# A change to a kernel

A Trainium2 kernel in Tile for eight cores. Each change is traced through the code before it is run; then its result is given, and at the end why.

## The inputs

From the reference program:

~~~python
D_MODEL = 1024
BATCH = 1
SEQ = 512
DEPTH = 1
CHUNK = 64
N_META = 16
HEAD_DIM = 64
N_Q_HEADS = 8
N_KV_HEADS = 2
Q_PER_KV = N_Q_HEADS // N_KV_HEADS
ATTN_WIDTH = N_Q_HEADS * HEAD_DIM
KV_WIDTH = N_KV_HEADS * HEAD_DIM
WINDOW = 128
WINDOW_CHUNKS = WINDOW // CHUNK
LRU_WIDTH = D_MODEL // 2
LRU_BLOCKS = 8
LRU_BLOCK = LRU_WIDTH // LRU_BLOCKS
CONV_WIDTH = 4
LRU_C = 8.0
MIX_WIDTH = ATTN_WIDTH + LRU_WIDTH
IN_WIDTH = ATTN_WIDTH + 2 * KV_WIDTH + 2 * LRU_WIDTH
D_FF = 2816
EPS = 1e-6
ATTN_SCALE = HEAD_DIM ** -0.5
NEG_INF = -1e30
kernel_name = "hymba_rglru_swa_sink_macaron"
_drawn_inputs = setup_float32
def setup_float32(seed: int = 0) -> dict:
    key = jax.random.key(0)
    ks = jax.random.split(key, 26)
    f32 = jnp.float32
    def nrm(k, shape, scale):
        return jax.random.normal(k, shape, f32) * scale
    def gain(k, shape):
        return 1.0 + 0.05 * jax.random.normal(k, shape, f32)
    a0 = jax.random.uniform(ks[14], (DEPTH, LRU_WIDTH), f32, minval=0.9, maxval=0.999)
    sig = a0 ** (1.0 / LRU_C)
    lru_lambda = jnp.log(sig) - jnp.log1p(-sig)
    return {
        "x": nrm(ks[0], (BATCH, SEQ, D_MODEL), 1.0),
        "meta_tokens": nrm(ks[1], (N_META, D_MODEL), 1.0),
        "ffn1_norm": gain(ks[2], (DEPTH, D_MODEL)),
        "ffn1_w_gate": nrm(ks[3], (DEPTH, D_MODEL, D_FF), D_MODEL ** -0.5),
        "ffn1_w_up": nrm(ks[4], (DEPTH, D_MODEL, D_FF), D_MODEL ** -0.5),
        "ffn1_w_down": nrm(ks[5], (DEPTH, D_FF, D_MODEL), D_FF ** -0.5),
        "mix_norm": gain(ks[6], (DEPTH, D_MODEL)),
        "w_in": nrm(ks[7], (DEPTH, D_MODEL, IN_WIDTH), D_MODEL ** -0.5),
        "attn_sinks": nrm(ks[8], (DEPTH, N_Q_HEADS), 1.0),
        "conv_w": nrm(ks[9], (DEPTH, CONV_WIDTH, LRU_WIDTH), CONV_WIDTH ** -0.5),
        "conv_b": nrm(ks[10], (DEPTH, LRU_WIDTH), 0.02),
        "lru_wa": nrm(ks[11], (DEPTH, LRU_BLOCKS, LRU_BLOCK, LRU_BLOCK), LRU_BLOCK ** -0.5),
        "lru_ba": nrm(ks[12], (DEPTH, LRU_BLOCKS, LRU_BLOCK), 0.02),
        "lru_wx": nrm(ks[13], (DEPTH, LRU_BLOCKS, LRU_BLOCK, LRU_BLOCK), LRU_BLOCK ** -0.5),
        "lru_bx": nrm(ks[15], (DEPTH, LRU_BLOCKS, LRU_BLOCK), 0.02),
        "lru_lambda": lru_lambda,
        "attn_out_norm": gain(ks[16], (DEPTH, ATTN_WIDTH)),
        "lru_out_norm": gain(ks[17], (DEPTH, LRU_WIDTH)),
        "w_out": nrm(ks[18], (DEPTH, MIX_WIDTH, D_MODEL), MIX_WIDTH ** -0.5),
        "ffn2_norm": gain(ks[19], (DEPTH, D_MODEL)),
        "ffn2_w_gate": nrm(ks[20], (DEPTH, D_MODEL, D_FF), D_MODEL ** -0.5),
        "ffn2_w_up": nrm(ks[21], (DEPTH, D_MODEL, D_FF), D_MODEL ** -0.5),
        "ffn2_w_down": nrm(ks[22], (DEPTH, D_FF, D_MODEL), D_FF ** -0.5),
        "final_norm": gain(ks[23], (D_MODEL,)),
    }
def setup_float32(seed=0):
    import zlib
    import numpy as np
    out = dict(_drawn_inputs(seed))
    spreads = {}
    factors = {'attn_sinks': 8.0, 'lru_ba': 8.0, 'lru_bx': 8.0, 'ffn2_norm': 3.917}
    for name, (base, spread) in spreads.items():
        noise = np.random.default_rng([zlib.crc32(name.encode()), seed]).standard_normal(out[name].shape)
        drawn = base * np.exp(spread * noise) if base else spread * noise
        out[name] = __import__('jax').numpy.asarray(drawn.astype(out[name].dtype))
    for name, factor in factors.items():
        out[name] = (out[name] * factor).astype(out[name].dtype)
    return out
def setup_inputs():
    return {k: jnp.asarray(v).astype(jnp.bfloat16) for k, v in setup_float32(0).items()}
~~~

## The kernel

This version passes the check below. Parts that the changes do not touch are left out, as marked.

~~~python
import math
from concourse import mybir
import concourse.bass as bass
from concourse.libnrt import PhysicalAddress
from concourse.masks import make_identity
from concourse.kernels.custom_comms.operand import DstId, remote_transfer
from concourse.replica_groups import get_dma_mask_from_physical, logical_to_physical_core_id
BF = mybir.dt.bfloat16
F = mybir.dt.float32
A = mybir.AluOpType
AF = mybir.ActivationFunctionType
AX = mybir.AxisListType
G8 = [list(range(8))]
EPS = 1e-6
FS = (128, 128, 96)
HW = (272, 256)
LN_EXP = "natural_log_exp_and_others"
EXP_TANH = "exp_and_others"
RSQRT = "abs_reciprocal_sqrt_and_small"
def input_shard_spec():
    C = ("core_a", "core_b", "hbm")
    return {
        "ffn1_w_gate": (None, None, C),
        "ffn1_w_up": (None, None, C),
        "ffn1_w_down": (None, C, None),
        "ffn2_w_gate": (None, None, C),
        "ffn2_w_up": (None, None, C),
        "ffn2_w_down": (None, C, None),
    }
def kernel(tc, ins, outs):
    nc = tc.nc
    out = outs[0]
    V, S, P, T, Q = nc.vector, nc.scalar, nc.gpsimd, nc.tensor, nc.sync
    x, meta = ins["x"], ins["meta_tokens"]
    with tc.sbuf_pool(name="sb", bufs=1) as sb, \
# ... lines 36 to 38 left out
        with tc.manual_schedule():
            def bank(name, dt=F, n=512):
                return pp.tile([128, n], dt, name=name, tag="b")
            def dep(a, b, why="order"):
                tc.add_manual_dep(a.ins, b.ins.name, mybir.DependencyInfo(mybir.DependencyClass.Sync, mybir.DependencyReason.DATA), reason=why)
            bigs = []
            def big(out_, in_, after=None):
                i = Q.dma_start(out=out_, in_=in_)
                if len(bigs) >= 3:
                    dep(i, bigs[-3])
                if after is not None:
                    dep(i, after)
                bigs.append(i)
                return i
            S.preload_act_table(AF.Silu)
            zer = sb.tile([128, 180], BF, name="zer")
            V.memset(zer[:], 0.0)
            ones = sb.tile([128, 128], BF, name="ones")
            V.memset(ones[:], 1.0)
            hA_ = ph.tile([128, 512], F, name="hA", tag="hA")
            hB_ = ph.tile([128, 512], F, name="hB", tag="hB")
            hT = [t[:, 0:332].rearrange("p (c r) -> p c r", c=4) for t in (hA_, hB_)]
            def hcol(c):
                return hT[c // 4][:, c % 4, :]
            def warm2(n):
                t = bank("wm")
                for _ in range(n):
                    T.matmul(t[:, 0:180], ones[:], zer[:], start=True, stop=True)
            def warm(n, fresh=False, after=None):
                for k in range(n):
                    m = T.matmul(hA_[:, 332:512], ones[:], zer[:], start=fresh, stop=fresh, skip_group_check=True)
                    if after is not None and k == 0:
                        dep(m, after)
            xn = [sb.tile([128, 2, 1024], BF, name=f"xn{i}", tag=f"u{i}") for i in range(2)]
            xb = {3: xn[0][:, 0, :], 2: xn[0][:, 1, :], 1: xn[1][:, 0, :], 0: xn[1][:, 1, :]}
            xv = x[0, :, :].rearrange("(s b t) d -> b s t d", s=8, b=4)
            mn = sb.tile([16, 1024], BF, name="mn")
            par = sb.tile([52, 128], BF, name="par")
            wg1 = sb.tile([128, 8, 352], BF, name="wg1", tag="wg")
            wu1 = sb.tile([128, 8, 352], BF, name="wu1", tag="wu")
            wd1 = sb.tile([128, 3, 1024], BF, name="wd1", tag="wd1")
# ... lines 80 to 91 left out
            ident = sb.tile([128, 128], BF, name="ident")
            make_identity(nc, ident[:])
            epst = sb.tile([128, 1], F, name="epst")
            V.memset(epst[:], EPS)
            ssx = sb.tile([128, 5], F, name="ssx")
            V.memset(ssx[:], 0.0)
            nhalf = sb.tile([128, 5], F, name="nhalf")
            V.memset(nhalf[:], -0.5)
            tiny = sb.tile([128, 1], F, name="tiny")
            V.memset(tiny[:], 0.25 * (1.0 + 1.2e-7))
            den = sb.tile([128, 4], F, name="den")
            ssf = sb.tile([128, 5], BF, name="ssf")
            sel16 = sb.tile([128, 16], BF, name="sel16")
            self_ = sb.tile([128, 16], F, name="self_")
            V.tensor_reduce(out=self_[:], in_=ident[:].rearrange("p (r m) -> p m r", r=8), axis=AX.X, op=A.add)
            V.tensor_scalar(out=sel16[:], in0=self_[:], scalar1=0.5, scalar2=None, op0=A.mult)
            selB = sb.tile([128, 2, 32], BF, name="selB")
# ... lines 109 to 111 left out
            gsel = sb.tile([128, 4, 32], BF, name="gsel")
            gself = sb.tile([128, 32], F, name="gself")
            V.tensor_reduce(out=gself[:], in_=ident[:].rearrange("p (q m) -> p m q", q=4), axis=AX.X, op=A.add)
            V.tensor_copy(out=gsel[:], in_=gself[:].unsqueeze(1).to_broadcast([128, 4, 32]))
            id2 = sb.tile([128, 64], BF, name="id2")
            V.tensor_tensor(out=id2[:], in0=ident[:, 0:64], in1=ident[:, 64:128], op=A.add)
            sel3 = sb.tile([24, 3], BF, name="sel3")
            sel3f = sb.tile([24, 3], F, name="sel3f")
            V.tensor_reduce(out=sel3f[:], in_=ident[0:24, 0:24].rearrange("p (r m) -> p m r", r=8), axis=AX.X, op=A.add)
            V.tensor_scalar(out=sel3[:], in0=sel3f[:], scalar1=0.5, scalar2=None, op0=A.mult)
            ind = sb.tile([4, 332], BF, name="ind")
            V.tensor_copy(out=ind[:].rearrange("p (b r) -> p b r", b=4), in_=ident[0:4, 0:4].unsqueeze(2).to_broadcast([4, 4, 83]))
            V.memset(den[:], 0.0)
            mtab = sb.tile([128, 8], BF, name="mtab")
            V.memset(mtab[:], 0.0)
            V.memset(mtab[:, 0:1], -1e30 / 128)
            mrow = sb.tile([128, 128], BF, name="mrow")
# ... lines 129 to 131 left out
            xl = sb.tile([120, 1024], BF, name="xl")
            P.memset(xl[64:96, :], 0.0)
            qb = sb.tile([128, 4, 128], BF, name="qb")
            P.memset(qb[:], 0.0)
            oA = [sb.tile([128, 1024], BF, name=f"oA{i}") for i in range(4)]
            xt = sb.tile([128, 4, 86], BF, name="xt")
            P.memset(xt[:, :, 0:3], 0.0)
            b0 = sb.tile([128, 4, 64], F, name="b0")
            P.memset(b0[:], 0.0)
            d0 = sb.tile([128, 4, 9], F, name="d0")
# ... lines 142 to 149 left out
            rx = sb.tile([128, 5], F, name="rx")
            xnT = sb.tile([128, 8, 528], BF, name="xnT")
            g1 = sb.tile([128, 8], F, name="g1")
            def sumsq(col, src, n, eng):
                junk = wk.tile([128, 1024], BF, name="junk", bufs=2)
                if eng is S:
                    S.activation(out=junk[0:n], in_=src, func=AF.Square, accum_out=ssx[0:n, col:col + 1])
                else:
                    V.scalar_tensor_tensor(out=junk[0:n], in0=src, scalar=1.0, in1=src, op0=A.mult, op1=A.mult,
                                           accum_out=ssx[0:n, col:col + 1])
            def rstd(c0, c1):
                P.tensor_scalar(out=rx[:, c0:c1], in0=ssx[:, c0:c1], scalar1=1.0 / 1024, scalar2=EPS, op0=A.mult, op1=A.add)
                P.tensor_tensor(out=rx[:, c0:c1], in0=rx[:, c0:c1], in1=nhalf[:, c0:c1], op=A.pow)
            rbc = sb.tile([128, 528], F, name="rbc")
            def diag(col, n):
                dg = wk.tile([128, 128], BF, name="dg", bufs=5)
                V.tensor_scalar(out=dg[0:n, 0:n], in0=ident[0:n, 0:n], scalar1=rx[0:n, col:col + 1], scalar2=None, op0=A.mult)
                return dg
            def bcast(c0, c1, dgs):
                t = bank("rbc")
                for n, (a0, m, dg) in enumerate(dgs):
                    T.matmul(t[:, a0 - c0:a0 - c0 + m], ones[0:m, :], dg[0:m, 0:m], start=(n == 0), stop=(n == len(dgs) - 1),
                             skip_group_check=True)
                S.copy(out=rbc[:, c0:c1], in_=t[:, 0:c1 - c0])
            def xmm(b):
                ts = []
                for h in range(2):
                    t = bank("xt")
                    for c in range(4):
                        T.matmul(t[:, 128 * c:128 * c + 128], xb[b][:, 512 * h + 128 * c:512 * h + 128 * c + 128], ident[:],
                                 start=(c == 0), stop=(c == 3))
                    ts.append(t)
                return ts
            def xev(b, ts, h, eng):
                c0 = 16 + 128 * (3 - b)
                t = ts[h]
                if eng is V:
                    V.tensor_tensor(out=xnT[:, 4 * h:4 * h + 4, c0:c0 + 128], in0=t[:].rearrange("p (c r) -> p c r", c=4),
                                    in1=g1[:, 4 * h:4 * h + 4].unsqueeze(2).to_broadcast([128, 4, 128]), op=A.mult)
                else:
                    for c in range(4):
                        S.activation(out=xnT[:, 4 * h + c, c0:c0 + 128], in_=t[:, 128 * c:128 * c + 128], func=AF.Copy,
                                     scale=g1[:, 4 * h + c:4 * h + c + 1])
# ... lines 193 to 210 left out
            msel = sb.tile([128, 1], F, name="msel")
            V.tensor_copy(out=msel[:], in_=mtab[:, bass.ds(pid, 1)])
            V.tensor_scalar(out=mrow[:], in0=mrow[:], scalar1=msel[:], scalar2=None, op0=A.mult)
            rsel = sb.tile([120, 83], BF, name="rsel")
# ... lines 215 to 220 left out
            wqs = [sb.tile([128, 4, 512], BF, name=f"wqs{i}", tag=f"u{i}") for i in range(2)]
            wr = sb.tile([128, 8, 1280], BF, name="wr", tag="wr")
# ... lines 223 to 232 left out
            cb = sb.tile([4, 128], BF, name="cb")
            ba = sb.tile([4, 128], BF, name="ba")
            bx = sb.tile([4, 128], BF, name="bx")
# ... lines 236 to 238 left out
            act1 = sb.tile([128, 3, 528], BF, name="act1")
            actm = sb.tile([128, 3, 40], BF, name="actm")
            pm = sb.tile([40, 1024], BF, name="pm")
            pb = [sb.tile([128, 1024], BF, name=f"pb{b}", tag=f"pb{b}") for b in range(4)]
            rm = sb.tile([128, 1024], BF, name="rm")
            rh = sb.tile([24, 1024], BF, name="rh")
            rb = [sb.tile([128, 1024], BF, name=f"rb{b}", tag=f"rb{b}") for b in range(4)]
            rb0 = [sb.tile([128, 512], BF, name=f"rc0{h}", tag=f"rc0{h}") for h in range(2)]
            pb0 = [sb.tile([128, 512], BF, name=f"pc0{h}", tag=f"pc0{h}") for h in range(2)]
            def mm_half(w_, ts, mv, width):
                for k in range(8):
                    for f in range(3):
                        n = FS[f]
                        T.matmul(ts[f][0:n, 0:width], w_[:, k, 128 * f:128 * f + n], mv(k), start=(k == 0), stop=(k == 7),
                                 skip_group_check=True)
            def gsilu(f, gs, c0, width):
                n = FS[f]
                sg = wk.tile([128, 384], F, name="sg2", bufs=6)
                V.tensor_tensor(out=sg[0:n, 0:width], in0=gs[f][0:n, 0:width], in1=rbc[0:n, c0:c0 + width], op=A.mult)
                S.activation(out=sg[0:n, 0:width], in_=sg[0:n, 0:width], func=AF.Silu)
                return sg
            def glu(f, sg, us, dst, width):
                n = FS[f]
                V.tensor_tensor(out=dst, in0=us[f][0:n, 0:width], in1=sg[0:n, 0:width], op=A.mult)
            def rcopy(e, dst, src, rs):
                if rs is None:
                    return V.tensor_copy(out=dst, in_=src) if e is V else S.copy(out=dst, in_=src)
                if e is V:
                    return V.tensor_scalar(out=dst, in0=src, scalar1=rs, scalar2=None, op0=A.mult)
                return S.activation(out=dst, in_=src, func=AF.Copy, scale=rs)
            def down(act_ap, wd, m, dst, rs=None, fo=(0, 1, 2), mid=None):
                for c0, c1, e in ((0, 512, V), (512, 1024, S)):
                    t = bank("dn")
                    for i, f in enumerate(fo):
                        n = FS[f]
                        T.matmul(t[0:m, 0:c1 - c0], act_ap(f)[0:n], wd[0:n, f, c0:c1], start=(i == 0), stop=(i == 2))
                    if mid is not None and e is V:
                        mid()
                    rcopy(e, dst[0:m, c0:c1], t[0:m, 0:c1 - c0], rs)
            def down_mm(act_ap, wd, c0, c1):
                t = bank("dn")
                for f in range(3):
                    n = FS[f]
                    T.matmul(t[:, 0:c1 - c0], act_ap(f)[0:n], wd[0:n, f, c0:c1], start=(f == 0), stop=(f == 2))
                return t
            def mmf(w_, t, f, mv, width):
                n = FS[f]
                for k in range(8):
                    T.matmul(t[0:n, 0:width], w_[:, k, 128 * f:128 * f + n], mv(k), start=(k == 0), stop=(k == 7))
# ... lines 288 to 291 left out
            dgc = sb.tile([128, 16, 128], BF, name="dgc")
            us = []
            sgs = [gsilu(f, gs, 0, 272) for f in range(3)]
            def glu0(f):
                n = FS[f]
                glu(f, sgs[f], us, act1[0:n, f, 0:272], 272)
                V.tensor_tensor(out=actm[0:n, f, 0:16], in0=act1[0:n, f, 0:16], in1=rbc[0:n, 0:16], op=A.mult)
                V.tensor_tensor(out=actm[0:n, f, 16:40].rearrange("p (s j) -> p s j", s=8),
                                in0=act1[0:n, f, 0:128].rearrange("p (s t) -> p s t", s=8)[:, :, 13:16],
                                in1=rbc[0:n, 0:128].rearrange("p (s t) -> p s t", s=8)[:, :, 13:16], op=A.mult)
# ... lines 302 to 316 left out
            par_sb = sb.tile([128, 52], F, name="par_sb")
# ... lines 318 to 324 left out
            wab = sb.tile([128, 4, 128], BF, name="wab")
            wxb = sb.tile([128, 4, 128], BF, name="wxb")
# ... lines 327 to 331 left out
            def dgcp(i0, i1):
                for i in range(i0, i1):
                    P.tensor_scalar(out=dgc[:, i, :], in0=ident[:], scalar1=par_sb[:, 32 + i:33 + i], scalar2=None, op0=A.mult)
            def wload(w_, nm_):
                wv = ins[nm_][0].rearrange("(b h) i j -> h i b j", h=2)
                for h in range(2):
                    P.dma_start(out=w_[64 * h:64 * h + 64, :, 64 * h:64 * h + 64], in_=wv[h])
# ... lines 339 to 341 left out
            wq = [sb.tile([128, 4, 512], BF, name=f"wq{i}", tag=f"w{i}") for i in range(2)]
            def fold_win(k):
                V.tensor_scalar(out=wr[:, k, :], in0=wr[:, k, :], scalar1=gmix[:, k:k + 1], scalar2=None, op0=A.mult)
            gm8 = sb.tile([128, 8], F, name="gm8")
            V.tensor_scalar(out=gm8[:], in0=gmix, scalar1=0.125, scalar2=None, op0=A.mult)
            def fold_wq(k, e=V):
                if e is S:
                    S.activation(out=wq[k // 4][:, k % 4, :].rearrange("p (j h d) -> p j h d", j=4, h=2),
                                 in_=wqs[k // 4][:, k % 4, :].rearrange("p (h j d) -> p j h d", h=2, j=4),
                                 func=AF.Copy, scale=gm8[:, k:k + 1])
                    return
                V.tensor_scalar(out=wq[k // 4][:, k % 4, :].rearrange("p (j h d) -> p j h d", j=4, h=2),
                                in0=wqs[k // 4][:, k % 4, :].rearrange("p (h j d) -> p j h d", h=2, j=4),
                                scalar1=gmix[:, k:k + 1], scalar2=0.125, op0=A.mult, op1=A.mult)
            wo = sb.tile([128, 8, 1024], BF, name="wo")
            def fold_wo(k, e=V):
                g_ = ga[:, k:k + 1] if k < 4 else gl[:, k - 4:k - 3]
                if e is S:
                    return S.activation(out=wo[:, k, :], in_=wo[:, k, :], func=AF.Copy, scale=g_)
                V.tensor_scalar(out=wo[:, k, :], in0=wo[:, k, :], scalar1=g_, scalar2=None, op0=A.mult)
            for k in range(2):
                fold_win(k)
            with tc.collective(replica_groups=G8, shared_outs=[rm[:], rh[:]] + [r[:] for r in rb[1:] + rb0], sems=7) as cc:
                def send1(b):
                    i2 = cc.remote_dma_broadcast_einops(rb[b][:], pb[b][:], remote_sem=cc.sems[2 + b], rearrange="R (S p) f -> S (R p) f")
                    cc.wait_inc(cc.sems[2 + b], i2, acquire=[rb[b][:]])
                def blk(b):
                    return lambda f: act1[:, f, 16 + 128 * (3 - b):144 + 128 * (3 - b)]
                def hsum(b):
                    for c in range(8):
                        src = rb[b][:, 128 * c:128 * c + 128] if b else rb0[c // 4][:, 128 * (c % 4):128 * (c % 4) + 128]
                        T.matmul(hcol(c)[:, 16 * b:16 * b + 16], src, sel16[:],
                                 start=False, stop=(b == 0 and c % 4 == 3), skip_group_check=True)
# ... lines 375 to 411 left out
                sp = sb.tile([128, 4], F, name="sp")
                spm = sb.tile([128, 4], F, name="spm")
# ... lines 414 to 420 left out
                wg2 = sb.tile([128, 8, 352], BF, name="wg2", tag="wg")
                wu2 = sb.tile([128, 8, 352], BF, name="wu2", tag="wu")
                wd2 = sb.tile([128, 3, 1024], BF, name="wd2", tag="wd2")
                w2 = [(w_, ins[nm_][0].rearrange("(k p) f -> p k f", p=128)) for w_, nm_ in ((wg2, "ffn2_w_gate"), (wu2, "ffn2_w_up"))]
                wov = [ins["w_out"][0, 256 * h:256 * h + 256, :].rearrange("(k p) f -> p k f", p=64) for h in range(2)]
                def load_wo(i, h, after=None):
                    big(wo[64 * h:64 * h + 64, 2 * i:2 * i + 2, :], wov[h][:, 2 * i:2 * i + 2, :], after=after)
                load_wo(0, 0)
# ... lines 429 to 440 left out
                for c0, c1, e in ((0, 256, V), (256, 512, S), (512, 768, V), (768, 896, S), (896, 1024, V)):
                    tb = down_mm(blk(0), wd1, c0, c1)
                    ev0 = rcopy(e, pb0[c0 // 512][:, c0 % 512:c0 % 512 + c1 - c0], tb[:, 0:c1 - c0], rx[:, 4:5])
                S.preload_act_table_set(RSQRT)
                for k in range(5, 8):
                    fold_wq(k)
# ... lines 447 to 464 left out
                snk_b = sb.tile([128, 4], BF, name="snk_b")
                for h in range(2):
                    P.dma_start(out=snk_b[64 * h:64 * h + 64, :], in_=ins["attn_sinks"][0, 4 * h:4 * h + 4].partition_broadcast(64))
                gfin = sb.tile([128, 256], BF, name="gfin")
                for q in range(4):
                    P.dma_start(out=gfin[32 * q:32 * q + 32, :], in_=ins["final_norm"][256 * q:256 * q + 256].partition_broadcast(32))
            hb = sb.tile([128, 8, 83], BF, name="hb")
            sq = sb.tile([128, 8, 83], BF, name="sq")
            V.tensor_copy(out=hb[:, 0:4, :], in_=hT[0])
            S.copy(out=hb[:, 4:8, :], in_=hT[1])
            V.tensor_tensor(out=sq[:, 0:4, :], in0=hb[:, 0:4, :], in1=hb[:, 0:4, :], op=A.mult)
            S.activation(out=sq[:, 4:8, :], in_=hT[1], func=AF.Square)
            xpv = [bank("xp")[:, 0:166].rearrange("p (b r) -> p b r", b=2) for _ in range(2)]
            def xproj(b):
                for c in range(8):
                    T.matmul(xpv[b // 2][:, b % 2, :], wr[:, c, 256 + 128 * b:384 + 128 * b], hb[:, c, :],
                             start=(b % 2 == 0 and c == 0), stop=(b % 2 == 1 and c == 7), skip_group_check=True)
# ... lines 482 to 485 left out
            for b in range(1, 4):
                xproj(b)
            fold_wo(0)
            fold_wo(1)
            r1 = sb.tile([128, 83], F, name="r1")
            S.activation(out=r1[:], in_=ssb[:, 0:83], func=AF.Abs_reciprocal_sqrt, bias=epst[:], scale=1.0 / 1024)
            S.preload_act_table_set(EXP_TANH)
            fold_wo(4, S)
            kt = sb.tile([128, 83], BF, name="kt")
            vt = sb.tile([83, 128], BF, name="vt")
            r1n = sb.tile([83, 1], F, name="r1n")
            r1q = sb.tile([128, 1], F, name="r1q")
            rj = sb.tile([128, 83], F, name="rj")
            kAll = sb.tile([128, 8, 64], BF, name="kAll")
            vAll = sb.tile([64, 8, 128], BF, name="vAll")
            cAll = sb.tile([128, 8, 8], F, name="cAll")
            cs_ = sb.tile([128, 8], F, name="cs_")
            with tc.collective(replica_groups=G8, shared_outs=[kAll[:], vAll[:], cAll[:]], sems=3) as cc:
                for b in (0, 2):
                    V.tensor_tensor(out=xt[:, b:b + 2, 22:86], in0=xpv[b // 2][:, :, 0:64],
                                    in1=r1[:, 0:64].unsqueeze(1).to_broadcast([128, 2, 64]), op=A.mult)
                    gate_i = V.tensor_tensor(out=xt[:, b:b + 2, 3:22], in0=xpv[b // 2][:, :, 64:83],
                                             in1=r1[:, 64:83].unsqueeze(1).to_broadcast([128, 2, 19]), op=A.mult)
                xc = sb.tile([128, 4, 83], BF, name="xc")
                xcb = [bank("xc_p") for _ in range(2)]
                def conv(h):
                    for b in range(2 * h, 2 * h + 2):
                        for k in range(4):
                            T.matmul(xcb[h][:, 83 * (b % 2):83 * (b % 2) + 83], dgc[:, 4 * k + b, :], xt[:, b, k:k + 83],
                                     start=False, stop=(b % 2 == 1 and k == 3), skip_group_check=True)
                for h in range(2):
                    T.matmul(xcb[h][:, 0:166], cb[:], ind[:, 166 * h:166 * h + 166], start=True, stop=False, skip_group_check=True)
                conv(0)
                kv = bank("kv")
                for c in range(8):
                    T.matmul(kv[:, 0:83], wr[:, c, 0:128], hb[:, c, :], start=(c == 0), stop=False, skip_group_check=True)
                conv(1)
                V.tensor_copy(out=xc[:, 0:2, :], in_=xcb[0][:, 0:166].rearrange("p (b r) -> p b r", b=2))
                S.copy(out=xc[:, 2:4, :], in_=xcb[1][:, 0:166].rearrange("p (b r) -> p b r", b=2))
                V.tensor_tensor(out=kt[:], in0=kv[:, 0:83], in1=r1[:], op=A.mult)
                i0 = cc.remote_dma_broadcast_einops(kAll[:], kt[:, 0:64], remote_sem=cc.sems[0], repeat="R p f -> S p R f")
                cc.wait_inc(cc.sems[0], i0, acquire=[kAll[:]])
                V.scalar_tensor_tensor(out=rj[:, 0:64], in0=r1[:, 0:64], scalar=1.0, in1=id2[:], op0=A.mult, op1=A.mult, accum_out=r1q[:])
                V.scalar_tensor_tensor(out=rj[0:83, :], in0=r1[0:83, :], scalar=1.0, in1=ident[0:83, 0:83], op0=A.mult, op1=A.mult, accum_out=r1n[:])
                for i in range(4):
                    big(w2[0][0][:, 2 * i:2 * i + 2, :], w2[0][1][:, 2 * i:2 * i + 2, :], after=gate_i)
                for i in range(2):
                    big(w2[1][0][:, 2 * i:2 * i + 2, :], w2[1][1][:, 2 * i:2 * i + 2, :], after=gate_i)
                pidv = (pid + 7) % 8
                kpr = sb.tile([128, 64], BF, name="kpr")
                vpr = sb.tile([80, 128], BF, name="vpr")
                P.memset(vpr[64:80, :], 0.0)
                for k in range(2, 4):
                    fold_wo(k)
                V.tensor_copy(out=kpr[:], in_=kAll[:, bass.ds(pidv, 1), :].rearrange("p o f -> p (o f)"))
                qp = bank("qp")
                qpv = qp[:, 0:256].rearrange("p (b r) -> p b r", b=4)
                def qproj(b):
                    for c in range(8):
                        T.matmul(qpv[:, b, :], wq[c // 4][:, c % 4, 128 * b:128 * b + 128], hb[:, c, 0:64],
                                 start=(b == 0 and c == 0), stop=(b == 3 and c == 7), skip_group_check=True)
# ... lines 547 to 564 left out
                nsnk = sb.tile([128, 4], F, name="nsnk")
                V.tensor_scalar(out=nsnk[:], in0=snk_b[:], scalar1=-1.0, scalar2=None, op0=A.mult)
                tr = sb.tile([128, 4, 83], F, name="tr")
                ti = sb.tile([128, 4, 83], F, name="ti")
                la = sb.tile([128, 4, 83], F, name="la")
                aa = sb.tile([128, 4, 83], F, name="aa")
                e2 = sb.tile([128, 4, 83], F, name="e2")
                uu = sb.tile([128, 4, 83], F, name="uu")
                S.activation(out=tr[:], in_=rps[0], func=AF.Tanh, scale=0.5)
                S.activation(out=ti[:], in_=rps[1], func=AF.Tanh, scale=0.5)
                la_i = V.scalar_tensor_tensor(out=la[:], in0=tr[:], scalar=1.0, in1=sp[:].unsqueeze(2).to_broadcast([128, 4, 83]),
                                              op0=A.add, op1=A.mult)
                S.copy(out=qb[0:64, :, 0:64], in_=qpv[0:64])
                V.tensor_copy(out=qb[64:128, :, 64:128], in_=qpv[64:128])
                V.scalar_tensor_tensor(out=uu[:], in0=ti[:], scalar=1.0, in1=xc[:], op0=A.add, op1=A.mult)
                S.activation(out=aa[:], in_=la[:], func=AF.Exp)
                S.preload_act_table_set(RSQRT)
                nm = sb.tile([128, 4], F, name="nm")
                pr = sb.tile([128, 4, 144], BF, name="pr")
                es = sb.tile([128, 4], F, name="es")
# ... lines 585 to 595 left out
                    sps.append(tv)
                for c in range(8):
                    T.matmul(kv[0:83, 128:256], hb[:, c, :], wr[:, c, 128:256], start=False, stop=(c == 7), skip_group_check=True)
                vt_i = lambda: V.tensor_scalar(out=vt[:], in0=kv[0:83, 128:256], scalar1=r1n[:], scalar2=None, op0=A.mult)
                def pexp(j):
                    S.activation(out=pr[:, j, :], in_=sps[j // 2][:, j % 2, :], func=AF.Exp, bias=nm[:, j:j + 1], scale=r1q[:],
                                 accum_out=den[:, j:j + 1])
                gt = sb.tile([128, 4, 64], F, name="gt")
                gw = sb.tile([128, 4, 64], F, name="gw")
                V.tensor_tensor(out=gt[:], in0=gpv, in1=r1[:, 0:64].unsqueeze(1).to_broadcast([128, 4, 64]), op=A.mult)
                vv = sb.tile([128, 4, 83], F, name="vv")
                P.tensor_tensor(out=e2[:], in0=aa[:], in1=aa[:], op=A.mult)
                P.tensor_scalar(out=vv[:], in0=e2[:], scalar1=-0.25, scalar2=tiny[:], op0=A.mult, op1=A.add)
                for i in range(2):
                    V.tensor_reduce(out=nm[:, 2 * i:2 * i + 2], in_=sps[i], axis=AX.X, op=A.max, negate=True)
                V.scalar_tensor_tensor(out=nm[:], in0=nm[:], scalar=r1q[:], in1=nsnk[:], op0=A.mult, op1=A.min)
                V.tensor_tensor(out=es[:], in0=nm[:], in1=nsnk[:], op=A.subtract)
                ac = sb.tile([128, 4, 64], F, name="ac")
                ao = sb.tile([128, 4, 64], F, name="ao")
                P.tensor_copy(out=b0[:, :, 0:1], in_=aa[:, :, 19:20])
                P.memset(aa[:, :, 0:1], 0.0)
                P.memset(aa[:, :, 19:20], 0.0)
                P.tensor_copy(out=ao[:], in_=aa[:, :, 19:83])
                P.tensor_tensor(out=gw[:], in0=gt[:], in1=gt[:], op=A.mult)
                P.tensor_scalar(out=gw[:], in0=gw[:], scalar1=0.044715, scalar2=1.0, op0=A.mult, op1=A.add)
                P.tensor_tensor(out=gw[:], in0=gw[:], in1=gt[:], op=A.mult)
                warm(18, after=la_i)
                su_i = S.activation(out=e2[:], in_=e2[:], func=AF.Abs_reciprocal_sqrt, scale=-0.25, bias=tiny[:])
                S.preload_act_table_set(EXP_TANH)
                V.tensor_tensor(out=uu[:], in0=uu[:], in1=vv[:], op=A.mult)
                V.tensor_tensor(out=uu[:], in0=uu[:], in1=e2[:], op=A.mult)
                d1 = sb.tile([128, 4, 9], F, name="d1")
                hh = sb.tile([128, 4, 83], F, name="hh")
                V.tensor_tensor_scan(out=hh[:].rearrange("p b t -> p (b t)"), data0=aa[:].rearrange("p b t -> p (b t)"),
                                     data1=uu[:].rearrange("p b t -> p (b t)"), initial=0.0, op0=A.mult, op1=A.add)
                V.tensor_tensor_scan(out=ac[:].rearrange("p b t -> p (b t)"), data0=ao[:].rearrange("p b t -> p (b t)"),
                                     data1=b0[:].rearrange("p b t -> p (b t)"), initial=0.0, op0=A.mult, op1=A.add)
                V.tensor_copy(out=cs_[:, 0:4].unsqueeze(2), in_=ac[:, :, 63:64])
                cs_i = V.tensor_copy(out=cs_[:, 4:8].unsqueeze(2), in_=hh[:, :, 82:83])
                i0 = cc.remote_dma_broadcast_einops(cAll[:], cs_[:], remote_sem=cc.sems[2], repeat="R p f -> S p R f")
                cc.wait_inc(cc.sems[2], i0, acquire=[cAll[:]])
                vt_i()
                for k in range(5, 8):
                    fold_wo(k)
                i1 = cc.remote_dma_broadcast_einops(vAll[:], vt[0:64, :], remote_sem=cc.sems[1], repeat="R p f -> S p R f")
                cc.wait_inc(cc.sems[1], i1, acquire=[vAll[:]])
                for i in range(2, 4):
                    big(w2[1][0][:, 2 * i:2 * i + 2, :], w2[1][1][:, 2 * i:2 * i + 2, :], after=cs_i)
                big(wd2[:, 0:2, :], ins["ffn2_w_down"][0, 0:256, :].rearrange("(k p) f -> p k f", p=128), after=cs_i)
                big(wd2[0:96, 2, :], ins["ffn2_w_down"][0, 256:352, :], after=cs_i)
                warm(22, after=su_i)
                S.activation(out=es[:], in_=es[:], func=AF.Exp)
                for j in range(4):
                    pexp(j)
                S.activation(out=gw[:], in_=gw[:], func=AF.Tanh, scale=math.sqrt(2.0 / math.pi))
                S.preload_act_table_set(RSQRT)
            t1 = [bank("t1a", BF, 512), bank("t1b", BF, 512)]
            pt = [sb.tile([80, 512], BF, name=f"pt{a}") for a in range(2)]
            for h in range(2):
                hs = slice(2 * h, 2 * h + 2)
                V.tensor_tensor(out=den[:, hs], in0=den[:, hs], in1=es[:, hs], op=A.add)
                V.reciprocal(out=den[:, hs], in_=den[:, hs])
                for j in range(2 * h, 2 * h + 2):
                    V.tensor_scalar(out=pr[:, j, :], in0=pr[:, j, :], scalar1=den[:, j:j + 1], scalar2=None, op0=A.mult)
                for j in range(2 * h, 2 * h + 2):
                    for a in range(2):
                        T.transpose(t1[a][0:80, 128 * j:128 * j + 128], pr[:, j, 64 - 64 * a:144 - 64 * a], ident[:])
            yl = sb.tile([128, 4, 64], F, name="yl")
            acg = sb.tile([128, 4, 64], F, name="acg")
            hhg = sb.tile([128, 4, 64], F, name="hhg")
            cc_ = sb.tile([128, 4, 9], F, name="cc_")
            car = sb.tile([128, 4], F, name="car")
            V.tensor_copy(out=d1[:, :, 0:1], in_=hh[:, :, 15:16])
            V.scalar_tensor_tensor(out=gt[:], in0=gw[:], scalar=1.0, in1=gt[:], op0=A.add, op1=A.mult)
            P.tensor_tensor(out=acg[:], in0=gt[:], in1=ac[:], op=A.mult)
            V.tensor_copy(out=pt[0][:], in_=t1[0][0:80, :])
            V.tensor_copy(out=pt[1][:], in_=t1[1][0:80, :])
            V.tensor_copy(out=vpr[0:64, :], in_=vAll[:, bass.ds(pidv, 1), :].rearrange("p o f -> p (o f)"))
            V.tensor_copy(out=d0[:, :, 1:9], in_=cAll[:, :, 0:4].rearrange("p r b -> p b r"))
            V.tensor_copy(out=d1[:, :, 1:9], in_=cAll[:, :, 4:8].rearrange("p r b -> p b r"))
            V.tensor_tensor_scan(out=cc_[:].rearrange("p b t -> p (b t)"), data0=d0[:].rearrange("p b t -> p (b t)"),
                                 data1=d1[:].rearrange("p b t -> p (b t)"), initial=0.0, op0=A.mult, op1=A.add)
            V.scalar_tensor_tensor(out=hhg[:], in0=gt[:], scalar=0.5, in1=hh[:, :, 19:83], op0=A.mult, op1=A.mult)
            V.tensor_scalar(out=car[:].unsqueeze(2), in0=cc_[:, :, bass.ds(pid, 1)], scalar1=0.5, scalar2=None, op0=A.mult)
            for b in range(4):
                V.scalar_tensor_tensor(out=yl[:, b, :], in0=acg[:, b, :], scalar=car[:, b:b + 1], in1=hhg[:, b, :], op0=A.mult, op1=A.add)
            warm2(6)
            yp = bank("yp")
            for a, v_ in ((0, vt), (1, vpr)):
                for h in range(2):
                    T.matmul(yp[64 * h:64 * h + 64, 0:256], v_[0:80, 64 * h:64 * h + 64],
# ... lines 687 to 689 left out
            sqa = sb.tile([128, 4, 64], BF, name="sqa")
            S.activation(out=sqa[:], in_=ypv, func=AF.Square)
            warm2(4)
            ssa = bank("ssa")
            for j in range(4):
                T.matmul(ssa[:, 0:64], ones[:], sqa[:, j, :], start=(j == 0), stop=(j == 3))
            sql = sb.tile([128, 4, 64], BF, name="sql")
            ra = sb.tile([128, 64], F, name="ra")
            S.activation(out=ra[:], in_=ssa[:, 0:64], func=AF.Abs_reciprocal_sqrt, bias=epst[:], scale=1.0 / 512)
            S.activation(out=sql[:], in_=yl[:], func=AF.Square)
            ya = sb.tile([128, 4, 64], BF, name="ya")
            V.tensor_tensor(out=ya[:], in0=ypv, in1=ra[:].unsqueeze(1).to_broadcast([128, 4, 64]), op=A.mult)
            def wout(k0, y, last, cr=range(8)):
                for c in cr:
                    for k in range(4):
                        T.matmul(hcol(c)[:, 0:64], wo[:, k0 + k, 128 * c:128 * c + 128], y[:, k, :],
                                 start=False, stop=(last and k == 3 and c % 4 == 3), skip_group_check=True)
# ... lines 707 to 711 left out
            rl = sb.tile([128, 64], F, name="rl")
            S.activation(out=rl[:], in_=ssl[:, 0:64], func=AF.Abs_reciprocal_sqrt, bias=epst[:], scale=1.0 / 512)
            yb = sb.tile([128, 4, 64], BF, name="yb")
            V.tensor_tensor(out=yb[:], in0=yl[:], in1=rl[:].unsqueeze(1).to_broadcast([128, 4, 64]), op=A.mult)
            wout(4, yb, True)
            RW = ((48, 16), (0, 48))
            h2a = [sb.tile([128, 8, 8, w], BF, name=f"h2a{i}", tag=("u0", "wd1")[i]) for i, (_, w) in enumerate(RW)]
            hi = [sb.tile([128, 8, w], BF, name=f"hi{i}") for i, (_, w) in enumerate(RW)]
            hf = sb.tile([128, 8, 64], BF, name="hf")
            lo = sb.tile([128, 8, 64], BF, name="lo")
            sq2 = sb.tile([128, 8, 64], BF, name="sq2")
            r2 = sb.tile([128, 64], F, name="r2")
            r2A = sb.tile([128, 8, 64], F, name="r2A")
            C0, C1 = slice(0, 4), slice(4, 8)
            def g2b(cs, w):
                return g2[:, cs].unsqueeze(2).to_broadcast([128, cs.stop - cs.start, w])
            V.tensor_tensor(out=hi[0][:, C0, :], in0=hT[0][:, :, 48:64], in1=g2b(C0, 16), op=A.mult)
            S.copy(out=hf[:, C0, :], in_=hT[0][:, :, 0:64])
            V.tensor_tensor(out=hi[0][:, C1, :], in0=hT[1][:, :, 48:64], in1=g2b(C1, 16), op=A.mult)
            V.tensor_copy(out=hf[:, C1, :], in_=hT[1][:, :, 0:64])
            S.activation(out=sq2[:, C0, :], in_=hf[:, C0, :], func=AF.Square)
            S.activation(out=sq2[:, C1, :], in_=hf[:, C1, :], func=AF.Square)
            for i, cs in enumerate((C0, C1)):
                V.tensor_tensor(out=lo[:, cs, :], in0=hT[i][:, :, 0:64], in1=hf[:, cs, :], op=A.subtract)
            V.tensor_tensor(out=hi[1][:], in0=hf[:, :, 0:48], in1=g2b(slice(0, 8), 48), op=A.mult)
            ss2 = bank("ss2")
            for c in range(8):
                T.matmul(ss2[:, 0:64], ones[:], sq2[:, c, :], start=(c == 0), stop=(c == 7))
            S.activation(out=r2[:], in_=ss2[:, 0:64], func=AF.Abs_reciprocal_sqrt, bias=epst[:], scale=1.0 / 1024)
            rc = [sb.tile([128, 1024], BF, name=f"rc{b}", tag=f"rb{b}") for b in range(4)]
            pc = [sb.tile([128, 1024], BF, name=f"pc{b}", tag=f"pb{b}") for b in range(4)]
            x0 = sb.tile([64, 4096], BF, name="x0", tag="wr")
            pc0 = [x0[:, 1024 * u:1024 * u + 1024] for u in range(2)]
            rc0 = [x0[:, 2048 + 1024 * u:3072 + 1024 * u] for u in range(2)]
            sel8 = sb.tile([64, 2, 32], BF, name="sel8")
            act2 = sb.tile([128, 3, 512], BF, name="act2")
            rf = sb.tile([128, 5], F, name="rf")
            ot = [sb.tile([128, 256], BF, name=f"ot{g}") for g in range(5)]
            S.preload_act_table(AF.Silu)
            with tc.collective(replica_groups=G8, shared_outs=[h[:] for h in h2a] + [r2A[:]] + [r[:] for r in rc[1:]] + rc0 + [o[:] for o in oA], sems=15) as cc:
                def sendh(i):
                    i0 = cc.remote_dma_broadcast_einops(h2a[i][:], hi[i][:], remote_sem=cc.sems[i], repeat="R p c f -> S p R c f")
                    cc.wait_inc(cc.sems[i], i0, acquire=[h2a[i][:]])
# ... lines 755 to 758 left out
                V.memset(sel8[:], 0.0)
                V.tensor_reduce(out=self_[0:64, 0:8], in_=ident[0:64, 0:64].rearrange("p (r m) -> p m r", r=8), axis=AX.X, op=A.add)
                for u in range(2):
                    V.tensor_scalar(out=sel8[:, u, 8 * u:8 * u + 8], in0=self_[0:64, 0:8], scalar1=0.5, scalar2=None, op0=A.mult)
                fpA = ph.tile([128, 512], F, name="fpA", tag="hA")
                fpB = ph.tile([128, 512], F, name="fpB", tag="hB")
                fps = [None, fpB[:, 0:256], fpA[:, 0:256], fpA[:, 0:256], None]
                P0, NR = (0, 16, 0, 16, 8), (8, 16, 16, 16, 8)
                def resid(t, b):
                    for v in (hf, lo):
                        for cp in range(2):
                            for q in range(4):
                                T.matmul(t[32 * q:32 * q + 32, 128 * cp:128 * cp + 128], v[:, 2 * q + cp, 16 * b:16 * b + 32], ident[:],
                                         start=(v is hf and cp == 0), stop=False, skip_group_check=True)
                resid(fpA, 2)
                resid(fpB, 0)
                def mv2(i):
                    return lambda k: h2a[i][:, :, k, :].rearrange("p s (b t) -> p b s t", t=16)
                def send2(b):
                    i2 = cc.remote_dma_broadcast_einops(rc[b][:], pc[b][:], remote_sem=cc.sems[2 + b], rearrange="R (S p) f -> S (R p) f", local_sem=cc.sems[13])
                    cc.wait_inc(cc.sems[2 + b], i2, acquire=[rc[b][:]])
                def blk2(b):
                    return lambda f: act2[:, f, 128 * ((b + 1) % 4):128 * ((b + 1) % 4) + 128]
                def fsum(b):
                    for q in range(4):
                        if b % 4:
                            T.matmul(fps[b][32 * q:32 * q + 32, :], selB[:, P0[b] // 16, :], rc[b][:, 256 * q:256 * q + 256],
                                     start=False, stop=True, skip_group_check=True)
                        else:
                            T.matmul(fps[b][32 * q:32 * q + 32, :], sel8[:, b // 4, :], rc0[b // 4][:, 256 * q:256 * q + 256],
                                     start=False, stop=True, skip_group_check=True)
                def fsq(n):
                    junk = wk.tile([128, 256], BF, name="fjunk")
                    with nc.allow_low_precision(reason="quarter-row sums of squares, added in float32 by the tensor engine"):
                        S.activation(out=junk[:], in_=fps[n], func=AF.Square, accum_out=ssf[:, n:n + 1])
                def final(n):
                    fnorm(n)
                    fout(n)
                def fout(n):
                    V.scalar_tensor_tensor(out=ot[n][:], in0=fps[n], scalar=rf[:, n:n + 1], in1=gfin[:], op0=A.mult, op1=A.mult)
                def fnorm(n):
                    t = bank("fs")
                    T.matmul(t[:, 0:1], gsel[:].rearrange("p a m -> p (a m)"), ssf[:, n:n + 1], start=True, stop=True)
                    S.activation(out=rf[:, n:n + 1], in_=t[:, 0:1], func=AF.Abs_reciprocal_sqrt, bias=epst[:], scale=1.0 / 1024)
# ... lines 803 to 835 left out
                def gate2(f, i, gs):
                    n = FS[f]
                    r0, w = RW[i]
                    rv = r2A[0:n, :, r0:r0 + w].rearrange("p s (b t) -> p b s t", t=16)
                    v4 = lambda t: t.rearrange("p (b s t) -> p b s t", s=8, t=16)
                    sg = wk.tile([128, 384], F, name="sg2", bufs=6)
                    o = sg[0:n, 0:8 * w]
                    V.tensor_tensor(out=v4(o), in0=v4(gs[f][0:n, 0:8 * w]), in1=rv, op=A.mult)
                    S.activation(out=o, in_=o, func=AF.Silu)
                    P.tensor_tensor(out=v4(o), in0=v4(o), in1=rv, op=A.mult)
                    return sg
                def to0(t, s):
                    return t.rearrange("p (u s t) -> p u s t", u=2, s=s)
                def from0(t, s):
                    return t.rearrange("p (s u t) -> p u s t", u=2, s=s)
                def up2(f, i, us, sg, cols):
                    for a, e in cols:
                        if i == 1 and a == 0:
                            V.tensor_tensor(out=to0(act2[:, f, 128:256], 8), in0=from0(us[f][:, 0:128], 8), in1=from0(sg[:, 0:128], 8), op=A.mult)
                            continue
                        V.tensor_tensor(out=act2[:, f, 128 * i + a:128 * i + e], in0=us[f][:, a:e], in1=sg[:, a:e], op=A.mult)
                def mvh(i, h):
                    return lambda k: h2a[i][:, 4 * h:4 * h + 4, k, :].rearrange("p s (b t) -> p b s t", t=16)
# ... lines 859 to 871 left out
                def rest_act(i, t1, t2):
                    r0, w = RW[i]
                    o1 = wk.tile([128, 384], F, name="sg2", bufs=6)
                    o2 = wk.tile([128, 192], F, name="sg3", bufs=2)
                    def rv(p0, p1, s0, s1):
                        return r2A[p0:p1, s0:s1, r0:r0 + w].rearrange("p s (b t) -> p b s t", t=16)
                    def v4(t, n):
                        return t.rearrange("p (b s t) -> p b s t", s=n, t=16)
# ... lines 880 to 899 left out
                def mmx(w_, t, f, mv):
                    for k in range(8):
                        T.matmul(t, w_[:, k, 128 * f:128 * f + 128], mv(k), start=False, stop=(k == 7), skip_group_check=True)
# ... lines 903 to 927 left out
                def sum3():
                    fsum(3)
                    fsq(3)
# ... lines 931 to 969 left out
~~~

## The check

Each version is built for the chip and then run in the instruction-level simulator with its race detector on. The run must end, and the outputs must be finite and agree with the reference within bounds. A version can fail by a data race, a semaphore race, a deadlock, NaN or inf, wrong values, a read of memory that it has not written, or a refusal by the build. The simulator fills memory that was never written with NaN and refuses most reads of bytes that still belong to an earlier tile. Tile gives a tile its slot at its first write; tiles of one tag take their slots in the order in which the code first writes them, while other ready work may be reordered; a deadlock over slots is found when the kernel is built.

## Change 1, to the kernel above

~~~diff
--- before.py
+++ after.py
@@ -522,6 +522,7 @@
                 conv(1)
                 V.tensor_copy(out=xc[:, 0:2, :], in_=xcb[0][:, 0:166].rearrange("p (b r) -> p b r", b=2))
                 S.copy(out=xc[:, 2:4, :], in_=xcb[1][:, 0:166].rearrange("p (b r) -> p b r", b=2))
+                fold_wo(6, S)
                 V.tensor_tensor(out=kt[:], in0=kv[:, 0:83], in1=r1[:], op=A.mult)
                 i0 = cc.remote_dma_broadcast_einops(kAll[:], kt[:, 0:64], remote_sem=cc.sems[0], repeat="R p f -> S p R f")
                 cc.wait_inc(cc.sems[0], i0, acquire=[kAll[:]])
@@ -535,7 +536,7 @@
                 kpr = sb.tile([128, 64], BF, name="kpr")
                 vpr = sb.tile([80, 128], BF, name="vpr")
                 P.memset(vpr[64:80, :], 0.0)
-                for k in range(2, 4):
+                for k in (2, 3, 5):
                     fold_wo(k)
                 V.tensor_copy(out=kpr[:], in_=kAll[:, bass.ds(pidv, 1), :].rearrange("p o f -> p (o f)"))
                 qp = bank("qp")
@@ -578,7 +579,7 @@
                 V.tensor_copy(out=qb[64:128, :, 64:128], in_=qpv[64:128])
                 V.scalar_tensor_tensor(out=uu[:], in0=ti[:], scalar=1.0, in1=xc[:], op0=A.add, op1=A.mult)
                 S.activation(out=aa[:], in_=la[:], func=AF.Exp)
-                S.preload_act_table_set(RSQRT)
+                S.preload_act_table_set(LN_EXP)
                 nm = sb.tile([128, 4], F, name="nm")
                 pr = sb.tile([128, 4, 144], BF, name="pr")
                 es = sb.tile([128, 4], F, name="es")
@@ -603,9 +604,7 @@
                 gt = sb.tile([128, 4, 64], F, name="gt")
                 gw = sb.tile([128, 4, 64], F, name="gw")
                 V.tensor_tensor(out=gt[:], in0=gpv, in1=r1[:, 0:64].unsqueeze(1).to_broadcast([128, 4, 64]), op=A.mult)
-                vv = sb.tile([128, 4, 83], F, name="vv")
                 P.tensor_tensor(out=e2[:], in0=aa[:], in1=aa[:], op=A.mult)
-                P.tensor_scalar(out=vv[:], in0=e2[:], scalar1=-0.25, scalar2=tiny[:], op0=A.mult, op1=A.add)
                 for i in range(2):
                     V.tensor_reduce(out=nm[:, 2 * i:2 * i + 2], in_=sps[i], axis=AX.X, op=A.max, negate=True)
                 V.scalar_tensor_tensor(out=nm[:], in0=nm[:], scalar=r1q[:], in1=nsnk[:], op0=A.mult, op1=A.min)
@@ -620,23 +619,21 @@
                 P.tensor_scalar(out=gw[:], in0=gw[:], scalar1=0.044715, scalar2=1.0, op0=A.mult, op1=A.add)
                 P.tensor_tensor(out=gw[:], in0=gw[:], in1=gt[:], op=A.mult)
                 warm(18, after=la_i)
-                su_i = S.activation(out=e2[:], in_=e2[:], func=AF.Abs_reciprocal_sqrt, scale=-0.25, bias=tiny[:])
-                S.preload_act_table_set(EXP_TANH)
-                V.tensor_tensor(out=uu[:], in0=uu[:], in1=vv[:], op=A.mult)
+                S.activation(out=e2[:], in_=e2[:], func=AF.Ln, scale=-0.25, bias=tiny[:])
+                su_i = S.activation(out=e2[:], in_=e2[:], func=AF.Exp, scale=0.5)
+                V.tensor_tensor_scan(out=ac[:].rearrange("p b t -> p (b t)"), data0=ao[:].rearrange("p b t -> p (b t)"),
+                                     data1=b0[:].rearrange("p b t -> p (b t)"), initial=0.0, op0=A.mult, op1=A.add)
                 V.tensor_tensor(out=uu[:], in0=uu[:], in1=e2[:], op=A.mult)
                 d1 = sb.tile([128, 4, 9], F, name="d1")
                 hh = sb.tile([128, 4, 83], F, name="hh")
                 V.tensor_tensor_scan(out=hh[:].rearrange("p b t -> p (b t)"), data0=aa[:].rearrange("p b t -> p (b t)"),
                                      data1=uu[:].rearrange("p b t -> p (b t)"), initial=0.0, op0=A.mult, op1=A.add)
-                V.tensor_tensor_scan(out=ac[:].rearrange("p b t -> p (b t)"), data0=ao[:].rearrange("p b t -> p (b t)"),
-                                     data1=b0[:].rearrange("p b t -> p (b t)"), initial=0.0, op0=A.mult, op1=A.add)
                 V.tensor_copy(out=cs_[:, 0:4].unsqueeze(2), in_=ac[:, :, 63:64])
                 cs_i = V.tensor_copy(out=cs_[:, 4:8].unsqueeze(2), in_=hh[:, :, 82:83])
                 i0 = cc.remote_dma_broadcast_einops(cAll[:], cs_[:], remote_sem=cc.sems[2], repeat="R p f -> S p R f")
                 cc.wait_inc(cc.sems[2], i0, acquire=[cAll[:]])
                 vt_i()
-                for k in range(5, 8):
-                    fold_wo(k)
+                fold_wo(7)
                 i1 = cc.remote_dma_broadcast_einops(vAll[:], vt[0:64, :], remote_sem=cc.sems[1], repeat="R p f -> S p R f")
                 cc.wait_inc(cc.sems[1], i1, acquire=[vAll[:]])
                 for i in range(2, 4):
@@ -647,7 +644,9 @@
                 S.activation(out=es[:], in_=es[:], func=AF.Exp)
                 for j in range(4):
                     pexp(j)
-                S.activation(out=gw[:], in_=gw[:], func=AF.Tanh, scale=math.sqrt(2.0 / math.pi))
+                S.activation(out=gw[:], in_=gw[:], func=AF.Exp, scale=-2.0 * math.sqrt(2.0 / math.pi))
+                S.activation(out=gw[:], in_=gw[:], func=AF.Ln, bias=1.0)
+                S.activation(out=gw[:], in_=gw[:], func=AF.Exp, scale=-1.0)
                 S.preload_act_table_set(RSQRT)
             t1 = [bank("t1a", BF, 512), bank("t1b", BF, 512)]
             pt = [sb.tile([80, 512], BF, name=f"pt{a}") for a in range(2)]
@@ -666,17 +665,17 @@
             cc_ = sb.tile([128, 4, 9], F, name="cc_")
             car = sb.tile([128, 4], F, name="car")
             V.tensor_copy(out=d1[:, :, 0:1], in_=hh[:, :, 15:16])
-            V.scalar_tensor_tensor(out=gt[:], in0=gw[:], scalar=1.0, in1=gt[:], op0=A.add, op1=A.mult)
-            P.tensor_tensor(out=acg[:], in0=gt[:], in1=ac[:], op=A.mult)
             V.tensor_copy(out=pt[0][:], in_=t1[0][0:80, :])
             V.tensor_copy(out=pt[1][:], in_=t1[1][0:80, :])
             V.tensor_copy(out=vpr[0:64, :], in_=vAll[:, bass.ds(pidv, 1), :].rearrange("p o f -> p (o f)"))
+            V.tensor_tensor(out=gt[:], in0=gw[:], in1=gt[:], op=A.mult)
+            P.tensor_tensor(out=acg[:], in0=gt[:], in1=ac[:], op=A.mult)
             V.tensor_copy(out=d0[:, :, 1:9], in_=cAll[:, :, 0:4].rearrange("p r b -> p b r"))
             V.tensor_copy(out=d1[:, :, 1:9], in_=cAll[:, :, 4:8].rearrange("p r b -> p b r"))
             V.tensor_tensor_scan(out=cc_[:].rearrange("p b t -> p (b t)"), data0=d0[:].rearrange("p b t -> p (b t)"),
                                  data1=d1[:].rearrange("p b t -> p (b t)"), initial=0.0, op0=A.mult, op1=A.add)
-            V.scalar_tensor_tensor(out=hhg[:], in0=gt[:], scalar=0.5, in1=hh[:, :, 19:83], op0=A.mult, op1=A.mult)
-            V.tensor_scalar(out=car[:].unsqueeze(2), in0=cc_[:, :, bass.ds(pid, 1)], scalar1=0.5, scalar2=None, op0=A.mult)
+            V.tensor_tensor(out=hhg[:], in0=gt[:], in1=hh[:, :, 19:83], op=A.mult)
+            V.tensor_copy(out=car[:].unsqueeze(2), in_=cc_[:, :, bass.ds(pid, 1)])
             for b in range(4):
                 V.scalar_tensor_tensor(out=yl[:, b, :], in0=acg[:, b, :], scalar=car[:, b:b + 1], in1=hhg[:, b, :], op0=A.mult, op1=A.add)
             warm2(6)
~~~

### Trace

1. Hunks in the diff's order.
 - `fold_wo(6, S)` is added after the copy into `xc[:, 2:4, :]`; it touches `wo[:, 6, :]` and `gl[:, 2:3]`.
 - `for k in (2, 3, 5)` puts slice 5 of `wo` earlier on V.
 - After `aa`'s Exp, the preloaded table set becomes LN_EXP.
 - `vv` and its P instruction go.
 - `e2` is made by Ln then Exp in place; the EXP_TANH preload goes; `uu *= vv` goes; the `ac` scan moves ahead of `uu *= e2`; `su_i` is now the Exp.
 - The later V loop becomes `fold_wo(7)`.
 - `gw`'s Tanh becomes Exp, Ln, Exp.
 - `gt`, `acg`, `hhg` and `car` lose their halves; `gt` and `acg` are formed after the `vpr` copy.
 - No semaphore or PSUM bank changes.

2. Is each slice of `wo` folded exactly once? Before: 0, 1, 4 (S), 2, 3, then 5, 6, 7. After: 0, 1, 4 (S), 6 (S), 2, 3, 5, then 7. Each of 0 to 7 occurs once. For k = 6, `gl[:, k - 4:k - 3]` is `gl[:, 2:3]`; for k = 5 it is `gl[:, 1:2]`. The S form, `S.activation(out=wo[:, k, :], ..., func=AF.Copy, scale=g_)`, is an ACTIVATE with a [128,1] scale on SBUF operands, which the Trainium skill's ScalarE page allows. The products are the same.

3. Are slices 5 and 6 loaded before their earlier folds? `load_wo(i, h)` writes `wo[64h:64h+64, 2i:2i+2, :]` from `wov[h]`, which has four slices of 64 rows, so it fills only slices 0 to 3. `fold_wo(4, S)` already stands before this collective, so slice 4's load precedes it. The loads of slices 5 and 6 lie among omitted lines; the printed part shows only `load_wo(0, 0)`. The printed `big` calls after `gate_i` start on `w2`, without any `wo` load among them. The loads of slices 5 and 6 cannot be located from the printed lines, so this stays a small residual. Nothing printed contradicts an earlier load.

4. Can the earlier fold on S close a waiting cycle? S would wait for a `wo` load; the printed loads that wait on late work are the `w2` and `wd2` ones (`after=gate_i`, `after=cs_i`). `gate_i` is a V write of `xt` reading `xpv` and `r1`; `r1` was made on S before the new fold. `xc[:, 2:4, :]` is copied before the fold too, so the gates can proceed. On V, `fold_wo(5)` stands before the `kpr` copy, and needs only the load and `gl`. No back edge from either fold is visible.

5. Does LN_EXP serve every function to the next switch? `tr` and `ti` use Tanh before the preload, as does `aa`'s Exp. After it the printed S work is Ln, Exp on `e2`, Exp on `es`, four `pexp` Exps, then Exp, Ln, Exp on `gw`. The ScalarE page says that this set holds both exp and ln, and that copy appears in every set. The only Tanh afterwards, on `gw`, is gone. RSQRT is preloaded before `sqa`, `ra` and `rl`. Omitted lines 585 to 595 may use S, and are not guessed at.

6. Is the root equal? Let v = 0.25(1 + 1.2e-7) - 0.25·a². Before, `uu·vv·rsqrt(|v|)`, that is uu·√v. Now exp(0.5·ln v) = √v, times `uu`. Removing the `vv` product therefore matches. `e2` is squared on P from `aa` before `P.memset(aa[:, :, 0:1], 0.0)`, so zeros do not enter it.

7. Could Ln meet zero or a negative value, where the absolute value used to protect? That needs a² above about 1 + 1.2e-7. `la = (tr + 1)·sp`, with `aa` its Exp. Inputs draw a0 in 0.9 to 0.999, so log a0 is about -0.105 to -0.001 before bf16 rounding of lambda, and the gate multiplies it by a sigmoid. With a sigmoid of 0.5, a is about 0.9995 and v about 2.5e-4. Even a sigmoid of 0.01 gives la near -1e-5 and v near 5e-6, over a hundred times the 3e-8 of `tiny`. `lru_ba` has spread 0.16, too small to saturate tanh. If tanh did reach -1, a would be 1 and v still be the float32 step above 0.25, which is positive. No NaN follows.

8. GELU. The old result is 0.5·g·(1 + tanh(c·w)), c = √(2/π). The new chain gives E = exp(-2c·w), L = ln(1 + E), exp(-L) = 1/(1 + E) = sigmoid(2c·w), which equals 0.5(1 + tanh(c·w)). Can E overflow? That needs w under about -55, or g near -10. `gt` is a normalised projection with weights of spread 1024^-0.5, hence a spread near 1; g = -5 gives w near -10.6 and E near e^17. For large positive g, E goes to 0 and the result to 1. Finite. The bias 1.0 on Ln is an immediate, a form that the ScalarE page lists.

9. Halves. `gt = gw·gt` now holds the complete GELU. `hhg = gt·hh[:, :, 19:83]` drops its 0.5, and `car` is a plain copy of `cc_[:, :, pid]`. `yl = acg·car + hhg` = GELU·(ac·carry + hh). The old form had 0.5 once in each term, with twice the GELU in `gt`. Equal. Shapes: [128,4,1] on both sides of the `car` copy.

10. The `ac` scan moved. It reads `ao` and `b0`; P writes both (`b0[:, :, 0:1]`, then `ao` from columns 19 to 82 after column 19 is zeroed) before its `gw` work. That P work waits on V only for `gt`, issued earlier on V. V waiting for P here closes no cycle. `ac` is next read by the `cs_` copy, after the scan. Tile tracks these dependencies, including S's in-place Ln to Exp on `e2`, and P's `gw` before S's first Exp.

11. Order around `su_i`: `warm(22, after=su_i)` now waits for the Exp on S, which depends on P's `e2`, not on the tensor engine's later work. Moving `gt` and `acg` past the `pt` and `vpr` copies leaves `gt` written before `acg` on P and `hhg` on V. `yl` waits for both. `vv` has no remaining printed reader.

12. Weighing: the algebra closes in both chains, and the riskiest new access is S's read of `wo[:, 6, :]`, whose loading call is not printed. The lines that close most of it are `fold_wo(4, S)`, showing slice 4's load already traced there, and the `big` calls after `gate_i`, which already turn to `w2`. The Ln domain is closed by `tiny` and the a0 range. The forecast is a pass.

Verdict before the run: it passes the check (chance of passing: 87 in 100).

### Result

The version passed the check.

## Why change 1 passed

A near version was refused by the build:

~~~text
AssertionError: tensor_scalar on nc.gpsimd: op0=pow and op1=bypass must each be one of bypass, add, subtract, mult, max, min, is_equal, is_gt, is_ge, is_le, is_lt, the Pool engine's TENSOR_SCALAR op set (neuron-cc: NCC_IXCG966 "Instruction engine check failed (Pool)"; a bit-vector op pair is a Vector-engine-only form there, NCC_IBIR766). not_equal and the bit-vector ops run on nc.vector.tensor_scalar; divide, pow, mod and abs_max on neither engine's tensor_scalar
~~~

From that version to this one (the hunks that bear on the fault; 4 others are left out):

~~~diff
--- before.py
+++ after.py
@@ -580,11 +580,5 @@
                 V.scalar_tensor_tensor(out=uu[:], in0=ti[:], scalar=1.0, in1=xc[:], op0=A.add, op1=A.mult)
                 S.activation(out=aa[:], in_=la[:], func=AF.Exp)
-                ac = sb.tile([128, 4, 64], F, name="ac")
-                ao = sb.tile([128, 4, 64], F, name="ao")
-                S.activation(out=e2[:], in_=aa[:], func=AF.Square, scale=0.5)
-                S.copy(out=b0[:, :, 0:1], in_=aa[:, :, 19:20])
-                S.copy(out=ao[:], in_=aa[:, :, 19:83])
-                P.tensor_scalar(out=e2[:], in0=e2[:], scalar1=-1.0, scalar2=tiny[:], op0=A.mult, op1=A.add)
-                P.tensor_scalar(out=e2[:], in0=e2[:], scalar1=0.5, scalar2=None, op0=A.pow)
+                S.preload_act_table_set(LN_EXP)
                 nm = sb.tile([128, 4], F, name="nm")
                 pr = sb.tile([128, 4, 144], BF, name="pr")
@@ -610,18 +605,24 @@
                 gw = sb.tile([128, 4, 64], F, name="gw")
                 V.tensor_tensor(out=gt[:], in0=gpv, in1=r1[:, 0:64].unsqueeze(1).to_broadcast([128, 4, 64]), op=A.mult)
-                S.activation(out=gw[:], in_=gt[:], func=AF.Square)
-                S.activation(out=vt[:], in_=kv[0:83, 128:256], func=AF.Copy, scale=r1n[:])
+                P.tensor_tensor(out=e2[:], in0=aa[:], in1=aa[:], op=A.mult)
                 for i in range(2):
                     V.tensor_reduce(out=nm[:, 2 * i:2 * i + 2], in_=sps[i], axis=AX.X, op=A.max, negate=True)
                 V.scalar_tensor_tensor(out=nm[:], in0=nm[:], scalar=r1q[:], in1=nsnk[:], op0=A.mult, op1=A.min)
                 V.tensor_tensor(out=es[:], in0=nm[:], in1=nsnk[:], op=A.subtract)
+                ac = sb.tile([128, 4, 64], F, name="ac")
+                ao = sb.tile([128, 4, 64], F, name="ao")
+                P.tensor_copy(out=b0[:, :, 0:1], in_=aa[:, :, 19:20])
                 P.memset(aa[:, :, 0:1], 0.0)
                 P.memset(aa[:, :, 19:20], 0.0)
+                P.tensor_copy(out=ao[:], in_=aa[:, :, 19:83])
+                P.tensor_tensor(out=gw[:], in0=gt[:], in1=gt[:], op=A.mult)
                 P.tensor_scalar(out=gw[:], in0=gw[:], scalar1=0.044715, scalar2=1.0, op0=A.mult, op1=A.add)
                 P.tensor_tensor(out=gw[:], in0=gw[:], in1=gt[:], op=A.mult)
                 warm(18, after=la_i)
+                S.activation(out=e2[:], in_=e2[:], func=AF.Ln, scale=-0.25, bias=tiny[:])
+                su_i = S.activation(out=e2[:], in_=e2[:], func=AF.Exp, scale=0.5)
                 V.tensor_tensor_scan(out=ac[:].rearrange("p b t -> p (b t)"), data0=ao[:].rearrange("p b t -> p (b t)"),
                                      data1=b0[:].rearrange("p b t -> p (b t)"), initial=0.0, op0=A.mult, op1=A.add)
-                su_i = V.tensor_tensor(out=uu[:], in0=uu[:], in1=e2[:], op=A.mult)
+                V.tensor_tensor(out=uu[:], in0=uu[:], in1=e2[:], op=A.mult)
                 d1 = sb.tile([128, 4, 9], F, name="d1")
                 hh = sb.tile([128, 4, 83], F, name="hh")
~~~

The easiest place to break was the square root of `e2`. This version forms it on ScalarE, with `func=AF.Ln, scale=-0.25, bias=tiny[:]` and then `func=AF.Exp, scale=0.5`. Since exp(0.5·ln v) = √v, this replaces the old `vv` times `Abs_reciprocal_sqrt`.

The near version took the same root on Pool: `P.tensor_scalar(out=e2[:], in0=e2[:], scalar1=0.5, scalar2=None, op0=A.pow)`. The build refused it. The deciding rule comes from the message: Pool's `tensor_scalar` takes only a listed op set, and `pow` runs on neither engine's `tensor_scalar`. `op1=bypass` fits `scalar2=None`, and the removed line is the only printed difference with `A.pow`.

`rstd` in the passing kernel also uses `A.pow`, but through `P.tensor_tensor` with `nhalf`. The message speaks of `tensor_scalar` only, so that instruction form protects it.

`S.preload_act_table_set(LN_EXP)` names a set which, by the ScalarE page, holds both exp and ln. `tiny` lies one float32 step above 0.25, so Ln's argument stays positive in exact arithmetic even at a = 1. The simulator pass does not show this for the chip. There the page measures Exp errors up to 165 ULP on inputs in [1,2), and the absolute value that the old function took is gone. That case was not run.

The trace in hindsight. The forecast was right. Step 6 decided it: √v equals the removed `vv` product. Steps 8 and 9 close the GELU and the halves. One detail of step 1 is false: `gt` and `acg` carried no half. Only `hhg` and `car` had the factor 0.5; `gt` lost its added 1.0, and `acg` only moved. Step 9 has the sums right, so the forecast does not change.

Recounted: each `wo` slice 0 to 7 is folded once; E overflows only for w below about -55, that is g near -10; v is near 5e-6 at a sigmoid of 0.01, about 167 times 3e-8.

Steps 3 and 12 left open whether slice 6 is loaded before its earlier fold, since the call is not printed. The pass settles that for this build, as it does the feared cycle of step 4. Step 5 left lines 585 to 595 open. Step 7 assumes an exact Exp; its chip margin was not run.

To carry over. When a root is moved between engines, check the exact instruction form against that engine's op set: `pow` in Pool's `tensor_scalar` is refused at build. For a Ln and Exp replacement, check the table set and that Ln's argument stays positive.
